# A change to a kernel

A Trainium2 kernel in raw Bass. Each change is traced through the code before it is run; then its result is given, and at the end why.

## The inputs

From the reference program:

~~~python
D_MODEL = 1024
BATCH = 1
SEQ = 512
DEPTH = 1
D_MIX = D_MODEL
D_A = D_MIX // 2
D_B = D_MIX - D_A
CHUNK = 128
H_A = 4
HD_A = D_A // H_A
H_B = 4
HD_B = D_B // H_B
CONV_W = 31
D_FF = 4 * D_MODEL
IN_COLS = 2 * D_A + 2 * D_B
EPS = 1e-6
HEAD_DIM = 64
DSA_HEADS = 8
DIFF_HEADS = 4
DIFF_DIM = 64
IDX_HEADS = 8
IDX_DIM = 64
TOPK_MAX = 256
D_FF_2 = 4 * D_MODEL
ROPE_THETA = 10000.0
Q_BLOCK = 128
NEG = -1e30
DSA_W = DSA_HEADS * HEAD_DIM
DIFF_W = DIFF_HEADS * 2 * DIFF_DIM
MIX_W = DSA_W + DIFF_W
IN_SIZES = (DSA_W, DSA_W, DSA_W,
            IDX_HEADS * IDX_DIM, IDX_DIM, IDX_HEADS,
            DIFF_W, DIFF_W, DIFF_W)
IN_COLS_2 = int(sum(IN_SIZES))
SPLIT_POINTS = tuple(int(v) for v in np.cumsum(IN_SIZES)[:-1])
f32 = jnp.float32
_drawn_inputs = setup_inputs
def setup_inputs(seed=0):
    out = dict(first_inputs(seed))
    for name, value in second_inputs(seed + 1).items():
        if name != "x":
            out[name + "_2"] = value
    return out
def setup_inputs(seed=0):
    import zlib
    import numpy as np
    out = dict(_drawn_inputs(seed))
    spreads = {}
    factors = {'sgu_ln_g': 9.54,
     'sgu_ln_b': 23.607,
     'conv_ln_b': 3.391,
     'g_post_mix_2': 3.989,
     'g_pre_mlp_2': 12.617,
     'g_post_mlp_2': 45.136,
     'g_diff_sub_2': 12.129,
     'lambda_q1_2': 43.528,
     'lambda_k1_2': 200.0,
     'lambda_q2_2': 2.781,
     'sgu_b': 3.059}
    for name, (base, spread) in spreads.items():
        noise = np.random.default_rng([zlib.crc32(name.encode()), seed]).standard_normal(out[name].shape)
        drawn = base * np.exp(spread * noise) if base else spread * noise
        out[name] = __import__('jax').numpy.asarray(drawn.astype(out[name].dtype))
    for name, factor in factors.items():
        out[name] = (out[name] * factor).astype(out[name].dtype)
    return out
~~~

## The kernel

This version passes the check below. Parts that the changes do not touch are left out, as marked.

~~~python
from contextlib import ExitStack
import math
import numpy as np
import concourse.bass as bass
from concourse import mybir
F32 = mybir.dt.float32
F32R = mybir.dt.float32r
ALU = mybir.AluOpType
ACT = mybir.ActivationFunctionType
P = 128
D = 1024
S = 512
KT = D // P
TB = S // P
FF = 4 * D
FT = FF // P
FH = FT // 2
TAPS = 31
# ... lines 19 to 22 left out
DIFF_HEADS = 4
EPS = 1e-6
NEG = -1e30
TAKEN = -3e38
LAM_INIT = 0.8 - 0.6 * math.exp(0.0)
# ... lines 28 to 33 stand in the diff
C_OUT1 = C_U + 4
C_FF1 = C_OUT1 + 8
C_IDXK = C_FF1 + 4 * FH
C_QI = C_IDXK + 1
C_QD = C_QI + 4
C_KD = C_QD + 4
C_VD = C_KD + 4
C_VA = C_VD + 4
C_QA = C_VA + 4
# ... lines 43 to 46 left out
E_V, E_U, E_OUT1 = 8, 12, 16
E_FF1 = E_OUT1 + 16
E_P2 = E_FF1 + 2 * FH
E_VD = E_P2 + 13
E_VA = E_VD + 4
E_QA = E_VA + 4
E_OUT2 = E_QA + 8
E_FF2 = E_OUT2 + 8
# ... lines 55 to 61 stand in the diff
    return False, (n - DIFF_TILES) // TB, n % TB
def score_tile(n):
    return 2 * n if n < DIFF_TILES else DIFF_TILES + n
COLS = {}
_at = 0
for _name, _n in (("norm1", 8), ("norm2", 8), ("final", 8), ("pre_mix", 8), ("post_mix", 8),
                  ("pre_mlp", 8), ("post_mlp", 8), ("conv_b", 4), ("conv_g", 4), ("conv_lb", 4),
# ... lines 69 to 72 left out
ROW_LNG, ROW_LNB, ROW_BS, ROW_LAM = 0, S, 2 * S, 3 * S
NROWS = 3 * S + 4 * HD
def build(nc, a):
    ctx = ExitStack()
    with ctx:
# ... lines 78 to 86 left out
        def sem(name):
            return ctx.enter_context(nc.semaphore(name))
        x = sb("x", [P, KT, S])
        xh = sb("xh", [P, KT, S], F32R)
        xl = sb("xl", [P, KT, S], F32R)
        raw = [sb(f"raw{i}", [P, 1024]) for i in range(SLOTS)]
        wh = [sb(f"wh{i}", [P, 1024], F32R) for i in range(SLOTS)]
        wl = [sb(f"wl{i}", [P, 1024], F32R) for i in range(SLOTS)]
        uh_at = place[0]
        uh = sb("uh", [P, FH, S], F32R)
        ul_at = place[0]
        ul = sb("ul", [P, FH, S], F32R)
        ident = sb("ident", [P, P])
        ones = sb("ones", [P, P])
        center = sb("center", [P, P])
        mask = sb("mask", [P, S])
        inv = sb("inv", [P, 2])
        eps = sb("eps", [P, 1])
        cols = sb("cols", [P, NCOLS])
        rb = sb("rb", [P, S])
        ss = sb("ss", [P, S])
        sq = [sb(f"sq{i}", [P, S]) for i in range(2)]
# ... lines 109 to 113 left out
        tmp = [sb(f"tmp{i}", [P, S]) for i in range(4)]
        tmb = [sb(f"tmb{i}", [P, S]) for i in range(4)]
# ... lines 116 to 127 left out
        conv_a = at("conv_a", [P, 2, S], F32, ul_at + half)
        conv_o = at("conv_o", [P, 2, S], F32, ul_at + half + 4096)
# ... lines 130 to 134 left out
        ka = at("ka", [P, 4, S], F32, uh_at)
        qd = at("qd", [P, 4, S], F32, uh_at + 8192)
        kd = at("kd", [P, 4, S], F32, uh_at + 16384)
        qa = at("qa", [P, 4, S], F32, uh_at + 24576)
        va = at("va", [P, TB, 512], F32, ul_at)
        vd = at("vd", [P, TB, 512], F32, ul_at + 8192)
        ropey = at("ropey", [P, 2, 2, S], F32, ul_at + 16384)
# ... lines 142 to 146 left out
        cosr = at("cosr", [P, S], F32, behind + 10240)
        sinr = at("sinr", [P, S], F32, behind + 12288)
# ... lines 149 to 155 left out
        bank = [ctx.enter_context(nc.psum_tensor(f"bank{i}", [P, S], F32)) for i in range(8)]
        NB = bank[7]
        x_loaded = [sem(f"x_loaded{k}") for k in range(KT)]
        cols_loaded, rows_loaded, sguw_loaded, tables_loaded = (
            sem("cols_loaded"), sem("rows_loaded"), sem("sguw_loaded"), sem("tables_loaded"))
        raw_loaded = [sem(f"raw_loaded{i}") for i in range(SLOTS)]
        high_ready, split_ready, chunk_done = sem("high_ready"), sem("split_ready"), sem("chunk_done")
        slot_open = sem("slot_open")
        consts_ready, sguw_masked = sem("consts_ready"), sem("sguw_masked")
        sums_done, sd_ready, diag_ready, bc_done, bc_used = (
            sem("sums_done"), sem("sd_ready"), sem("diag_ready"), sem("bc_done"), sem("bc_used"))
# ... lines 167 to 174 stand in the diff
            sem("u_ready"), sem("v_stats"), sem("v_std"), sem("v_factor"), sem("v_normed"), sem("v_done"))
        mixed, mix_used = sem("mixed"), sem("mix_used")
        mixa_high, mixa_low, mixb_high, mixb_low = (
            sem("mixa_high"), sem("mixa_low"), sem("mixb_high"), sem("mixb_low"))
        square_ready, uh_ready, ul_ready = sem("square_ready"), sem("uh_ready"), sem("ul_ready")
        natural_done = sem("natural_done")
        gain_ready, second_mean, lam_dots, x3_ready = (
            sem("gain_ready"), sem("second_mean"), sem("lam_dots"), sem("x3_ready"))
        tables_scaled, rope_step, rope_ready = sem("tables_scaled"), sem("rope_step"), sem("rope_ready")
        rope_moved = [sem("rope_moved_even"), sem("rope_moved_odd")]
        ki_ready, ki_moved, wi_transposed, wnat_ready = (
            sem("ki_ready"), sem("ki_moved"), sem("wi_transposed"), sem("wnat_ready"))
        logit_done, relu_out, score_step, top_step = (
            sem("logit_done"), sem("relu_out"), sem("score_step"), sem("top_step"))
        scores_done, shifted, exp_done, probs_ready, turned, pT_ready, pv_done, o_kept = (
# ... lines 190 to 196 stand in the diff
        @block.sync
# ... lines 198 to 206 stand in the diff
                    sp.dma_start(raw[c][:], stream[bass.ds(i * SLOTS + c, 1), :, :].rearrange("a p n -> (a p) n")
                                 ).then_inc(raw_loaded[c], 16)
# ... lines 209 to 217 stand in the diff
            nc.gpsimd.memset(ident[:], 0.0).then_inc(consts_ready, 1)
            nc.gpsimd.memset(mask[:], 0.0).then_inc(consts_ready, 1)
            nc.gpsimd.memset(center[:], -1.0 / P).then_inc(consts_ready, 1)
            pool.wait_ge(consts_ready, 3)
# ... lines 222 to 228 left out
            nc.gpsimd.memset(inv[:, 0:1], 1.0 / D).then_inc(consts_ready, 1)
# ... lines 230 to 245 left out
            def split_rounds(first, last):
                with pool.Fori(first, last) as i:
                    for c in range(SLOTS):
# ... lines 249 to 252 left out
                        pool.wait_ge(high_ready, i * SLOTS + (c + 1))
                        low(c)
            split_rounds(1, C_FF2 // SLOTS + 1)
            pool.wait_ge(bc_used, 13)
            pool.wait_ge(evacuated, E_FF2)
            pool.wait_ge(y_scaled, 1)
            for k in range(1, KT):
                nc.gpsimd.tensor_tensor(y[:, k], y[:, k], rb[:], ALU.mult).then_inc(y_scaled, 1)
            split_rounds(C_FF2 // SLOTS + 1, CHUNKS // SLOTS)
            for n in range(CHUNKS // SLOTS * SLOTS, CHUNKS):
                pool.wait_ge(raw_loaded[n % SLOTS], 16 * (n // SLOTS + 1))
                pool.wait_ge(chunk_done, n - SLOTS + 1)
# ... lines 265 to 270 stand in the diff
            def three(out, wh_, wl_, mh, ml, start, stop):
                mm(out, wh_, mh, start=start, stop=False)
                mm(out, wh_, ml, start=False, stop=False)
                return mm(out, wl_, mh, start=False, stop=stop)
            def chunk_transposed(s, out, mh, ml, operand=None, tiles0=0, start=True, stop=True, halfway=None):
                for k in range(8):
                    if operand is not None:
                        pe.wait_ge(operand[0], operand[1] + k + 1)
                    ks = slice(k * P, k * P + P)
                    last = three(out, wh[s][:, ks], wl[s][:, ks], mh[:, tiles0 + k], ml[:, tiles0 + k],
                                 start and k == 0, stop and k == 7)
                    if k == 3 and halfway is not None:
                        halfway()
                last.then_inc(chunk_done, 1)
            def group_natural(n0, b0, before, between=()):
                for j in range(4):
                    s = (n0 + j) % SLOTS
                    pe.wait_ge(split_ready, n0 + j + 1)
                    for t in range(TB):
                        out = bank[(b0 + t) % 4][:]
                        ts = slice(t * P, t * P + P)
                        if j == 0:
                            pe.wait_ge(evacuated, before + t + 1)
                        for kk in range(2):
                            k = 2 * j + kk
                            ws = slice(kk * 512, kk * 512 + 512)
                            mm(out, xh[:, k, ts], wh[s][:, ws], start=k == 0, stop=False)
                            mm(out, xh[:, k, ts], wl[s][:, ws], start=False, stop=False)
                            last = mm(out, xl[:, k, ts], wh[s][:, ws], start=False, stop=k == 7)
                        if j == 3 and t < 3:
                            last.then_inc(natural_done, 1)
# ... lines 302 to 309 stand in the diff
                        s = (n0 + c) % SLOTS
                        if k == 0:
                            pe.wait_ge(split_ready, n0 + c + 1)
                            if evacuated_before is not None:
                                pe.wait_ge(evacuated, evacuated_before + c + 1)
                        last = three(bank[b][:], wh[s][:, ks], wl[s][:, ks], xh[:, k], xl[:, k], k == 0, k == 7)
                        if k == 7:
                            last.then_inc(chunk_done, 1)
            def norm_sums(i, src, which, ready, count, src2=None):
                if i >= 1:
                    pe.wait_ge(bc_used, i)
                pe.wait_ge(ready, count)
                for t in range(TB):
                    last = mm(NB[:, t:t + 1], src[:, t * P:t * P + P], inv[:, which:which + 1], start=True, stop=True)
                if src2 is not None:
                    for t in range(TB):
                        last = mm(NB[:, 4 + t:5 + t], src2[:, t * P:t * P + P], inv[:, which:which + 1],
                                  start=True, stop=True)
                last.then_inc(sums_done, 1)
            def norm_spread(i):
                pe.wait_ge(diag_ready, i + 1)
                mm(NB[:], ones[:], diag[:].rearrange("p a b -> p (a b)"), start=True, stop=True).then_inc(bc_done, 1)
# ... lines 332 to 339 stand in the diff
                    pe.wait_ge(v_done, TB)
                if h >= 2:
                    pe.wait_ge(mix_used, h - 1)
                out = bank[5 + h % 2]
                for c in range(TB):
                    mm(out[:, c * P:c * P + P], vg[:, c, h * P:h * P + P], sguw[:, h], start=True, stop=False)
                    last = mm(out[:, c * P:c * P + P], ones[0:1, :], rows[0:1, ROW_BS + h * P:ROW_BS + h * P + P],
# ... lines 347 to 365 stand in the diff
                pe.wait_ge(evacuated, n - 3)
                chunk_transposed(n % SLOTS, bank[m][:], xh, xl)
                if m == 0:
                    norm_sums(2, sq[1], 1, head_sq, 2)
                if m == 1:
                    norm_spread(2)
                if m == 2:
                    pe.wait_ge(rows_loaded, 16)
                    mix_tokens(0)
# ... lines 375 to 403 stand in the diff
                    first = 0
# ... lines 405 to 421 stand in the diff
                            pe.wait_ge(split_ready, r * 4 + (up0 + c + 1))
                            pe.wait_ge(evacuated, r * 4 + (e0 + h * FH + c - 3))
                            chunk_transposed((up0 + c) % SLOTS, bank[c][:], xh, xl)
                    dn0 = up0 + FH
                    for c in range(4):
                        o, kk = divmod(c, 2)
                        pe.wait_ge(split_ready, dn0 + c + 1)
                        if kk == 0 and down0 + 8 * h:
                            pe.wait_ge(down_out, down0 + 8 * h + o - 1)
                        chunk_transposed((dn0 + c) % SLOTS, bank[4 + o][:], uh, ul, tiles0=8 * kk,
                                         operand=(ul_ready, ul0 + h * FH + 8 * kk) if o == 0 else None,
# ... lines 433 to 471 left out
            for t in range(TB):
                last = nc.tensor.transpose(bank[6][:, t * 32:t * 32 + 32], tmp[3][64:96, t * P:t * P + P],
# ... lines 474 to 483 left out
            def scores(n):
                diff, h, tb = tile_of(n)
                N = (tb + 1) * P
                if n == 0:
                    for half_moved in rope_moved:
                        pe.wait_ge(half_moved, 16 * 8 * 3)
                    pe.wait_ge(relu_out, 24)
                if n == DIFF_TILES:
                    for half_moved in rope_moved:
                        pe.wait_ge(half_moved, 16 * 8 * 5)
                q, k = (qd, kd) if diff else (qa, ka)
                for g in ((2 * h, 2 * h + 1) if diff else (h,)):
                    i = score_tile(n) + (g % 2 if diff else 0)
                    if i >= 2:
                        pe.wait_ge(shifted, i - 1)
                    r = slice(64 * (g % 2), 64 * (g % 2) + 64)
                    mm(bank[4 + i % 2][:, 0:N], q[r, g // 2, tb * P:tb * P + P], k[r, g // 2, 0:N],
                       start=True, stop=True).then_inc(scores_done, 1)
            def turn(n):
# ... lines 503 to 509 left out
                for j in range(tb + 1):
                    last = nc.tensor.transpose(out[:, j * P:j * P + P], probs[2 * (n % 3)][:, j * P:j * P + P], ident[:])
                last.then_inc(turned, 1)
            def values(n):
# ... lines 514 to 518 left out
                else:
# ... lines 520 to 524 left out
                    elif tb == 0 and h % 2 == 0 and h:
                        pe.wait_ge(xl_ready, 3 * KT + 4 + pair - 1)
                pe.wait_ge(pT_ready, n + 1)
                for j in range(tb + 1):
                    last = mm(out[:, tb * P:tb * P + P], v[:, j, cs], pT[n % 2][:, j * P:j * P + P],
# ... lines 530 to 537 stand in the diff
                    values(n - 1)
                if n % 4 == 1 and 1 <= n // 4 <= DIFF_HEADS:
                    h = n // 4 - 1
                    norm_sums(8 + h, sq[h % 2], 1, head_sq, 5 + h)
                if n % 4 == 3 and 1 <= n // 4 <= DIFF_HEADS:
                    norm_spread(8 + n // 4 - 1)
# ... lines 544 to 546 left out
            for c, steps in enumerate(STEPS_AFTER):
                pe.wait_ge(split_ready, C_QA + c + 1)
                pe.wait_ge(evacuated, E_QA + max(c - 2, 0))
# ... lines 550 to 555 left out
            for m in range(8):
                n = C_OUT2 + m
                pe.wait_ge(split_ready, n + 1)
                if m >= 4:
                    pe.wait_ge(evacuated, E_OUT2 + m - 3)
                for k in range(8):
                    kt = (k + 4) % 8
                    if m == 0 and k >= 4:
                        pe.wait_ge(xl_ready, 3 * KT + 4 + kt + 1)
                    ks = slice(kt * P, kt * P + P)
                    last = three(bank[m % 4][:], wh[n % SLOTS][:, ks], wl[n % SLOTS][:, ks], xh[:, kt], xl[:, kt],
                                 k == 0, k == 7)
                last.then_inc(chunk_done, 1)
# ... lines 569 to 575 stand in the diff
            A = nc.scalar.activation
            act.dma_start(cols[:], a["cols"]).then_inc(cols_loaded, 16)
# ... lines 578 to 585 stand in the diff
                i = squares[0]
                if i >= 2:
                    act.wait_ge(sq_added, i - 1)
                A(sq[i % 2][:], src, ACT.Square, scale=scale).then_inc(sq_ready, 1)
                squares[0] += 1
            act.wait_ge(cols_loaded, 16)
            act.wait_ge(consts_ready, 11)
            for k in range(KT):
                act.wait_ge(x_loaded[k], 16)
                A(xh[:, k], x[:, k], ACT.Copy, scale=col("norm1", k)).then_inc(xh_ready, 1)
# ... lines 596 to 698 left out
            def move_rope(g, dst, m):
                act.wait_ge(rope_ready, g + 1)
                for hh in range(4):
                    for part in range(2):
                        p0 = 64 * (hh % 2) + 32 * part
                        act.dma_start(dst[p0:p0 + 32, 2 * m + hh // 2], ropey[32 * hh:32 * hh + 32, g % 2, part]
                                      ).then_inc(rope_moved[g % 2], 16)
# ... lines 706 to 768 left out
            def step(n):
                if 0 <= n < TILES:
                    keep_turned(n)
                if n + 2 < TILES:
                    exp(n + 2)
                if n % 4 == 0 and 1 <= n // 4 <= DIFF_HEADS:
                    keep_output(n // 4 - 1)
                if n % 4 == 1 and 1 <= n // 4 <= DIFF_HEADS:
                    norm_sd(8 + n // 4 - 1)
                if DIFF_TILES + 2 <= n < DIFF_TILES + 6:
                    h = n - DIFF_TILES - 2
                    act.wait_ge(chunk_done, C_OUT2)
                    act.wait_ge(bc_used, 9 + h)
                    A(xh[:, 4 + h], kept[h][:], ACT.Copy).then_inc(xh_ready, 1)
                if n > DIFF_TILES and n % 8 == 0:
                    pair = (n - DIFF_TILES) // 8 - 1
                    act.wait_ge(pv_done, n)
                    A(xh[:, pair], bank[(1, 6)[pair % 2]][:], ACT.Copy).then_inc(xh_ready, 1)
            step(-2)
            step(-1)
            n = 0
            for c, steps in enumerate(STEPS_AFTER):
# ... lines 791 to 800 stand in the diff
                act.wait_ge(chunk_done, C_OUT2 + k + 1)
                if k == 0:
                    act.wait_ge(sums_done, 11)
                    act.wait_ge(top_step, 6 * TOPK // 8 + 3)
# ... lines 805 to 811 stand in the diff
                square(x[:, k])
            norm_sd(13)
            norm_rb(13, rb)
            hidden(E_FF2, 2 * FH)
# ... lines 816 to 823 stand in the diff
            chain = [0]
            def link(ins):
                chain[0] += 1
                ins.then_inc(dve_chain, 1)
                dve.wait_ge(dve_chain, chain[0])
            def mul(out, p, q):
                return V.tensor_tensor(out, p, q, ALU.mult)
            squares = [0]
            lows = [0]
            def add_square(acc, first):
                i = squares[0]
                dve.wait_ge(sq_ready, i + 1)
                if first:
                    V.tensor_copy(acc[:], sq[i % 2][:]).then_inc(sq_added, 1)
                else:
                    dve.wait_ge(sq_added, i)
                    V.tensor_tensor(acc[:], acc[:], sq[i % 2][:], ALU.add).then_inc(sq_added, 1)
                squares[0] += 1
# ... lines 842 to 880 left out
            def conv(taps):
                for i in range(steps[0], steps[0] + taps):
                    j, t = divmod(i, TAPS)
                    if t == 0:
                        dve.wait_ge(glu_ready, j + 1)
                        if j >= 2:
                            dve.wait_ge(centered, j - 1)
                    acc = (conv_o if t % 2 else conv_a)[:, j % 2]
                    src = gpad[:, j, t:t + S]
                    w = col("conv_w", j * TAPS + t)
                    if t == 0:
                        ins = V.tensor_scalar(acc, src, w, col("conv_b", j), ALU.mult, ALU.add)
                    elif t == 1:
                        ins = V.tensor_scalar(acc, src, w, None, ALU.mult)
                    else:
# ... lines 896 to 905 stand in the diff
                dve.wait_ge(evacuated, E_U)
                if j >= 2:
                    dve.wait_ge(u_ready, j - 1)
                else:
                    dve.wait_ge(sig_ready, 4)
                mul(tmp[j % 2][:], bank[j % 4][:], rb[:]).then_inc(evacuated, 1)
            def head_scale(h):
                dve.wait_ge(bc_done, h + 2)
                if h >= 2:
                    dve.wait_ge(silu_ready, h - 1)
                mul(tmp[2 + h % 2][:], cm[:, h % 2], NB[:]).then_inc(bc_used, 1)
# ... lines 917 to 942 left out
            def out1(k, side):
                dve.wait_ge(chunk_done, C_OUT1 + 4 * side + k // 2 + 1)
                if side:
                    dve.wait_ge(evacuated, E_OUT1 + KT)
                V.tensor_tensor(x[:, k], bank[k % 4][:], x[:, k], ALU.add).then_inc(evacuated, 1)
# ... lines 948 to 1085 left out
            mul(cosr[:], cosr[:], rb[:]).then_inc(tables_scaled, 1)
            mul(sinr[:], sinr[:], rb[:]).then_inc(tables_scaled, 1)
            dve.wait_ge(tables_scaled, 2)
            dve.wait_ge(lam_dots, 2)
            dve.wait_ge(chunk_done, C_IDXK + 1)
            b0 = bank[0]
            link(mul(tmp[0][0:32, :], b0[0:32, :], cosr[0:32, :]))
            link(mul(tmp[1][0:32, :], b0[32:64, :], sinr[0:32, :]))
            link(V.tensor_tensor(tmb[0][0:32, :], tmp[0][0:32, :], tmp[1][0:32, :], ALU.subtract))
            link(mul(tmp[0][0:32, :], b0[32:64, :], cosr[0:32, :]))
            link(mul(tmp[1][0:32, :], b0[0:32, :], sinr[0:32, :]))
# ... lines 1097 to 1125 stand in the diff
                    N = (tb + 1) * P
                    dve.wait_ge(relu_out, i + 1)
                    w = wnat[:, tb, h:h + 1]
                    if h == 0:
                        dve.wait_ge(wnat_ready, 1)
                        ins = V.tensor_scalar(work[:, tb, 0:N], relus[i % 4][:, 0:N], w, None, ALU.mult)
# ... lines 1132 to 1175 left out
            def shift(n):
# ... lines 1177 to 1181 left out
                for e in range(2 if diff else 1):
# ... lines 1183 to 1185 left out
                    V.tensor_tensor_reduce(out=probs[slot][:, 0:N], in0=bank[4 + i % 2][:, 0:N], in1=m,
                                           scale=-ATT_SCALE, scalar=3e38, op0=ALU.add, op1=ALU.min,
# ... lines 1188 to 1207 left out
            def step(n):
                if 0 <= n < TILES:
                    normalise(n)
                if n + 2 < TILES:
                    shift(n + 2)
                if n % 4 == 2 and 1 <= n // 4 <= DIFF_HEADS:
                    norm_diag(8 + n // 4 - 1)
                if n % 4 == 0 and 2 <= n // 4 <= DIFF_HEADS + 1:
                    h = n // 4 - 2
                    dve.wait_ge(bc_done, 9 + h)
                    V.scalar_tensor_tensor(out=kept[h][:], in0=kept[h][:], scalar=diff_gain[:], in1=NB[:],
                                           op0=ALU.mult, op1=ALU.mult).then_inc(bc_used, 1)
                if DIFF_TILES + 3 <= n < DIFF_TILES + 7:
                    h = n - DIFF_TILES - 3
                    dve.wait_ge(bc_used, 9 + h)
                    low_of(4 + h, kept[h][:])
                if n > DIFF_TILES + 8 and n % 8 == 1:
                    pair = (n - DIFF_TILES) // 8 - 1
                    low_of(pair, bank[(1, 6)[pair % 2]][:])
            step(-2)
            step(-1)
            n = 0
            for c, steps in enumerate(STEPS_AFTER):
# ... lines 1231 to 1239 stand in the diff
                    for tb in range(1, TB):
                        N = (tb + 1) * P
                        V.tensor_scalar(work[:, tb, 0:N], work[:, tb, 0:N], TAKEN / 2, NEG, ALU.is_gt, ALU.mult
                                        ).then_inc(top_step, 1)
                    dve.wait_ge(top_step, marks[0] + 3)
            for m in range(n, TILES + 1):
                step(m)
            low_of(3, bank[6][:])
# ... lines 1248 to 1256 stand in the diff
                if k:
                    low_part(k - 1, x[:, k - 1], col("pre_mlp", k - 1))
                    add_square(ss, k == 1)
            dve.wait_ge(x4_step, KT)
            low_part(KT - 1, x[:, KT - 1], col("pre_mlp", KT - 1))
            add_square(ss, False)
            norm_diag(13)
            dve.wait_ge(bc_used, 14)
            hidden(0, E_FF2, 2 * FH, C_FF2)
            down_loop(C_FF2 + FH, y, False, 16)
            hidden(1, E_FF2, 2 * FH, C_FF2 + 2 * FH)
            for k in range(KT):
# ... lines 1269 to 1282 stand in the diff
    f = {k: np.asarray(v) for k, v in inputs.items()}
    f32 = np.float32
    def columns(v):
        return np.reshape(v, (-1, P)).T
# ... lines 1287 to 1335 left out
~~~

## The check

Each version is built for the chip and then run in the instruction-level simulator with its race detector on. The run must end, and the outputs must be finite and agree with the reference within bounds. A version can fail by a data race, a semaphore race, a deadlock, NaN or inf, wrong values, a read of memory that it has not written, or a refusal by the build. The simulator fills memory that was never written with NaN and refuses most reads of bytes that still belong to an earlier tile.

## Change 1, to the kernel above

~~~diff
--- before.py
+++ after.py
@@ -28,6 +28,7 @@
 IDX_SCALE = (8 ** -0.5) * (64 ** -0.5)
 ATT_SCALE = 64 ** -0.5
 SLOTS = 4
+POOL_TILES = 2
 C_GLU = 0
 C_V = C_GLU + 8
 C_U = C_V + 4
@@ -55,7 +56,6 @@
 DIFF_TILES = DIFF_HEADS * TB
 TILES = DIFF_TILES + HEADS * TB
 STEPS_AFTER = (2, 1, 2, 1, 2, 1, 1, 1)
-ROPE_AFTER = {1: 6, 3: 7, 5: 8, 7: 9}
 def tile_of(n):
     if n < DIFF_TILES:
         return True, n // TB, n % TB
@@ -167,8 +167,7 @@
         xh_ready, xl_ready, sq_ready, sq_added = sem("xh_ready"), sem("xl_ready"), sem("sq_ready"), sem("sq_added")
         evacuated, down_out = sem("evacuated"), sem("down_out")
         dve_chain = sem("dve_chain")
-        sig_ready, glu_ready, conv_step, conv_ready = (
-            sem("sig_ready"), sem("glu_ready"), sem("conv_step"), sem("conv_ready"))
+        sig_ready, glu_ready, conv_step = sem("sig_ready"), sem("glu_ready"), sem("conv_step")
         centered, cm_ready, head_sq, silu_ready = (
             sem("centered"), sem("cm_ready"), sem("head_sq"), sem("silu_ready"))
         u_ready, v_stats, v_std, v_factor, v_normed, v_done = (
@@ -190,7 +189,8 @@
             sem("scores_done"), sem("shifted"), sem("exp_done"), sem("probs_ready"), sem("turned"),
             sem("pT_ready"), sem("pv_done"), sem("o_kept"))
         lam_exp, nlam_ready = sem("lam_exp"), sem("nlam_ready")
-        y_scaled, x4_step, stored = sem("y_scaled"), sem("x4_step"), sem("stored")
+        y_scaled, y_gained, x4_step = sem("y_scaled"), sem("y_gained"), sem("x4_step")
+        result_step, pool_result, stored = sem("result_step"), sem("pool_result"), sem("stored")
         def col(name, k, n=1):
             return cols[:, COLS[name] + k:COLS[name] + k + n]
         block = ctx.enter_context(nc.Block())
@@ -198,9 +198,10 @@
         def _(sp):
             stream = a["wstream"]
             for k in range(KT):
+                for c in {0: (0,), 1: (1,), 7: (2,)}.get(k, ()):
+                    sp.dma_start(raw[c][:], stream[c]).then_inc(raw_loaded[c], 16)
                 sp.dma_start(x[:, k], a["xT"][k]).then_inc(x_loaded[k], 16)
-                for c in {0: (0,), 2: (1,), 7: (2, 3)}.get(k, ()):
-                    sp.dma_start(raw[c][:], stream[c]).then_inc(raw_loaded[c], 16)
+            sp.dma_start(raw[3][:], stream[3]).then_inc(raw_loaded[3], 16)
             with sp.Fori(1, CHUNKS // SLOTS) as i:
                 for c in range(SLOTS):
                     sp.wait_ge(split_ready, i * SLOTS + (c - SLOTS + 1))
@@ -209,9 +210,14 @@
             for n in range(CHUNKS // SLOTS * SLOTS, CHUNKS):
                 sp.wait_ge(split_ready, n - SLOTS + 1)
                 sp.dma_start(raw[n % SLOTS][:], stream[n]).then_inc(raw_loaded[n % SLOTS], 16)
-            for k in range(KT):
-                sp.wait_ge(x4_step, KT + 2 * k + 2)
+            vector_tiles = KT - POOL_TILES
+            for k in range(vector_tiles):
+                sp.wait_ge(result_step, 2 * (k - k % 2) + 3 + k % 2)
                 sp.dma_start(a["out"][k], x[:, k]).then_inc(stored, 16)
+                if k % 3 == 2:
+                    j = k // 3
+                    sp.wait_ge(pool_result, 2 * j + 2)
+                    sp.dma_start(a["out"][vector_tiles + j], x[:, vector_tiles + j]).then_inc(stored, 16)
             sp.wait_ge(stored, 16 * KT)
         @block.gpsimd
         def _(pool):
@@ -265,6 +271,12 @@
                 high(n % SLOTS)
                 pool.wait_ge(high_ready, n + 1)
                 low(n % SLOTS)
+            pool.wait_ge(bc_used, 15)
+            for j in range(POOL_TILES):
+                k = KT - POOL_TILES + j
+                nc.gpsimd.tensor_tensor(y[:, k], y[:, k], rb[:], ALU.mult).then_inc(pool_result, 1)
+                pool.wait_ge(pool_result, 2 * j + 1)
+                nc.gpsimd.tensor_tensor(x[:, k], x[:, k], y[:, k], ALU.add).then_inc(pool_result, 1)
         @block.tensor
         def _(pe):
             mm = nc.tensor.matmul
@@ -302,8 +314,10 @@
                     last.then_inc(chunk_done, 1)
                     for stage in between[j:j + 1]:
                         stage()
-            def several(n0, banks, operand, evacuated_before=None):
+            def several(n0, banks, operand, norm_at, norm, evacuated_before=None):
                 for k in range(8):
+                    if k == norm_at:
+                        norm()
                     pe.wait_ge(operand[0], operand[1] + k + 1)
                     ks = slice(k * P, k * P + P)
                     for c, b in enumerate(banks):
@@ -332,8 +346,9 @@
             def conv_center(h):
                 if h:
                     pe.wait_ge(cm_ready, h)
-                pe.wait_ge(conv_ready, h + 1)
-                mm(bank[4][:], center[:], conv_a[:, h % 2], start=True, stop=True).then_inc(centered, 1)
+                pe.wait_ge(conv_step, (h + 1) * TAPS)
+                mm(bank[4][:], center[:], conv_a[:, h % 2], start=True, stop=False)
+                mm(bank[4][:], center[:], conv_o[:, h % 2], start=False, stop=True).then_inc(centered, 1)
             def mix_tokens(h):
                 if h == 0:
                     pe.wait_ge(sguw_masked, 1)
@@ -347,19 +362,17 @@
                               start=False, stop=True)
                 last.then_inc(mixed, 1)
             pe.wait_ge(consts_ready, 11)
-            several(C_GLU, (0, 1), (xl_ready, 0))
-            norm_sums(0, ss, 0, sq_added, KT)
+            several(C_GLU, (0, 1), (xl_ready, 0), 7, lambda: norm_sums(0, ss, 0, sq_added, KT))
+            norm_spread(0)
             for n in range(C_GLU + 2, C_V):
                 pe.wait_ge(split_ready, n + 1)
                 if n >= 4:
                     pe.wait_ge(evacuated, n - 3)
-                chunk_transposed(n % SLOTS, bank[n % 4][:], xh, xl,
-                                 halfway=(lambda: norm_spread(0)) if n == C_GLU + 2 else None)
-                if n == C_GLU + 6:
+                chunk_transposed(n % SLOTS, bank[n % 4][:], xh, xl)
+                if n == C_GLU + 7:
                     conv_center(0)
-            norm_sums(1, sq[0], 1, head_sq, 1)
-            group_natural(C_V, 0, E_V - 4, between=(lambda: norm_spread(1), lambda: None, lambda: None,
-                                                    lambda: conv_center(1)))
+            group_natural(C_V, 0, E_V - 4, between=(lambda: norm_sums(1, sq[0], 1, head_sq, 1), lambda: norm_spread(1),
+                                                    lambda: None, lambda: conv_center(1)))
             for m in range(4):
                 n = C_U + m
                 pe.wait_ge(split_ready, n + 1)
@@ -375,29 +388,37 @@
                     mix_tokens(1)
             mix_tokens(2)
             mix_tokens(3)
-            for side in range(2):
-                for m in range(4):
-                    n = C_OUT1 + 4 * side + m
-                    pe.wait_ge(split_ready, n + 1)
-                    for o in range(2):
-                        used = E_OUT1 + 8 * side + 2 * m + o
+            def out1(side, m, ks):
+                n = C_OUT1 + 4 * side + m
+                pe.wait_ge(split_ready, n + 1)
+                for o in range(2):
+                    used = E_OUT1 + 8 * side + 2 * m + o
+                    if ks[0] == 0:
                         pe.wait_ge(evacuated, used - 3)
-                        for k in range(4):
-                            pe.wait_ge((mixa_low, mixb_low)[side], k + 1)
-                            ws = slice(k * 256 + o * P, k * 256 + o * P + P)
-                            last = three(bank[used % 4][:], wh[n % SLOTS][:, ws], wl[n % SLOTS][:, ws],
-                                         uh[:, 4 * side + k], ul[:, 4 * side + k], k == 0, k == 3)
+                    for k in ks:
+                        pe.wait_ge((mixa_low, mixb_low)[side], k + 1)
+                        ws = slice(k * 256 + o * P, k * 256 + o * P + P)
+                        last = three(bank[used % 4][:], wh[n % SLOTS][:, ws], wl[n % SLOTS][:, ws],
+                                     uh[:, 4 * side + k], ul[:, 4 * side + k], k == 0, k == 3)
+                if ks[-1] == 3:
                     last.then_inc(chunk_done, 1)
-                    if side == 0 and m == 0:
-                        conv_center(2)
-                    if side == 0 and m == 1:
-                        norm_sums(3, sq[0], 1, head_sq, 3)
-                    if side == 0 and m == 2:
-                        norm_spread(3)
-                    if side == 0 and m == 3:
-                        conv_center(3)
-                        norm_sums(4, sq[1], 1, head_sq, 4)
-                        norm_spread(4)
+            for m in range(4):
+                out1(0, m, range(4))
+                if m == 0:
+                    conv_center(2)
+                if m == 1:
+                    norm_sums(3, sq[0], 1, head_sq, 3)
+                if m == 2:
+                    norm_spread(3)
+            conv_center(3)
+            out1(1, 0, range(3))
+            norm_sums(4, sq[1], 1, head_sq, 4)
+            out1(1, 1, range(3))
+            norm_spread(4)
+            for m in range(2):
+                out1(1, m, range(3, 4))
+            for m in range(2, 4):
+                out1(1, m, range(4))
             def feed_forward(c0, e0, down0, xl0, ul0, i, squares, together):
                 for h in range(2):
                     up0 = c0 + 2 * FH * h
@@ -405,17 +426,17 @@
                     if h == 0:
                         first = 1
                         if together:
-                            several(up0, (0, 1, 2), (xl_ready, xl0), evacuated_before=e0 - 4)
+                            several(up0, (0, 1, 2), (xl_ready, xl0), 7, lambda: norm_sums(i, ss, 0, sq_added, squares),
+                                    evacuated_before=e0 - 4)
                         for c in range(3 if together else 0, 4):
                             pe.wait_ge(split_ready, up0 + c + 1)
                             pe.wait_ge(evacuated, e0 + c - 3)
                             chunk_transposed((up0 + c) % SLOTS, bank[c][:], xh, xl,
                                              operand=(xl_ready, xl0) if c == 0 else None,
-                                             halfway=(lambda: norm_sums(i, ss, 0, sq_added, squares))
-                                             if together else None)
+                                             halfway=(lambda: norm_spread(i)) if together else None)
                             if c == 0:
                                 norm_sums(i, ss, 0, sq_added, squares)
-                            if c == 1 or together:
+                            if c == 1:
                                 norm_spread(i)
                     with pe.Fori(first, FH // 4) as r:
                         for c in range(4):
@@ -530,8 +551,10 @@
                               start=j == 0, stop=j == tb)
                 last.then_inc(pv_done, 1)
             def step(n):
-                if n + 2 < TILES:
+                if n + 2 <= DIFF_TILES:
                     scores(n + 2)
+                if DIFF_TILES < n + 3 < TILES:
+                    scores(n + 3)
                 if 0 <= n < TILES:
                     turn(n)
                 if n >= 1:
@@ -569,7 +592,14 @@
             norm_sums(12, ss, 0, sq_added, 5 * KT)
             norm_spread(12)
             feed_forward(C_FF2, E_FF2, 16, 4 * KT, 2 * FH, 13, 6 * KT, True)
-            norm_sums(14, ss, 0, sq_added, 7 * KT)
+            pe.wait_ge(bc_used, 14)
+            pe.wait_ge(sq_added, 7 * KT - 1)
+            pe.wait_ge(sq_ready, 7 * KT)
+            for t in range(TB):
+                ts = slice(t * P, t * P + P)
+                mm(NB[:, t:t + 1], ss[:, ts], inv[:, 0:1], start=True, stop=False)
+                last = mm(NB[:, t:t + 1], sq[1][:, ts], inv[:, 0:1], start=False, stop=True)
+            last.then_inc(sums_done, 1)
             norm_spread(14)
         @block.scalar
         def _(act):
@@ -578,8 +608,10 @@
             def norm_sd(i):
                 act.wait_ge(sums_done, i + 1 if i < 7 else i)
                 A(sd[:, 0:TB], NB[:, 0:TB], ACT.Sqrt, bias=eps[:]).then_inc(sd_ready, 1)
-            def norm_rb(i, out):
+            def norm_rb(i, out, first=None):
                 act.wait_ge(bc_done, i + 1)
+                if first is not None:
+                    act.wait_ge(*first)
                 A(out[:], NB[:], ACT.Copy).then_inc(bc_used, 1)
             squares = [0]
             def square(src, scale=1.0):
@@ -791,10 +823,13 @@
                 for _ in range(steps):
                     step(n)
                     n += 1
-                if c in ROPE_AFTER:
+                if c == 7:
+                    step(n)
+                    n += 1
+                if c % 2:
                     if c == 5:
                         act.wait_ge(logit_done, 24)
-                    move_rope(ROPE_AFTER[c], (qa, ka)[c // 4], c // 2 % 2)
+                    move_rope(6 + c // 2, (qa, ka)[c // 4], c // 2 % 2)
             for m in range(n, TILES + 1):
                 step(m)
             for k in range(KT):
@@ -805,7 +840,7 @@
                 square(bank[k % 4][:])
                 A(y[:, k], bank[k % 4][:], ACT.Copy, scale=col("post_mix", k)).then_inc(evacuated, 1)
             norm_sd(12)
-            norm_rb(12, rb)
+            norm_rb(12, rb, first=(y_scaled, 1))
             for k in range(KT):
                 act.wait_ge(x4_step, k + 1)
                 A(xh[:, k], x[:, k], ACT.Copy, scale=col("pre_mlp", k)).then_inc(xh_ready, 1)
@@ -816,8 +851,11 @@
             for k in range(KT):
                 act.wait_ge(down_out, 24 + k + 1)
                 square(y[:, k])
+                if k < KT - 1:
+                    A(y[:, k], y[:, k], ACT.Copy, scale=col("post_mlp", k)).then_inc(y_gained, 1)
             norm_sd(14)
-            norm_rb(14, rb)
+            A(y[:, KT - 1], y[:, KT - 1], ACT.Copy, scale=col("post_mlp", KT - 1)).then_inc(y_gained, 1)
+            norm_rb(14, rb, first=(result_step, 2))
         @block.vector
         def _(dve):
             V = nc.vector
@@ -896,10 +934,6 @@
                         dve.wait_ge(conv_step, i - 1)
                         ins = V.scalar_tensor_tensor(out=acc, in0=src, scalar=w, in1=acc, op0=ALU.mult, op1=ALU.add)
                     ins.then_inc(conv_step, 1)
-                    if t == TAPS - 1:
-                        dve.wait_ge(conv_step, i + 1)
-                        V.tensor_tensor(conv_a[:, j % 2], conv_a[:, j % 2], conv_o[:, j % 2], ALU.add
-                                        ).then_inc(conv_ready, 1)
                 steps[0] += taps
             def u_scale(j):
                 dve.wait_ge(chunk_done, C_U + j + 1)
@@ -1097,29 +1131,30 @@
             V.tensor_tensor(tmb[1][0:32, :], tmp[0][0:32, :], tmp[1][0:32, :], ALU.add).then_inc(ki_ready, 1)
             V.scalar_tensor_tensor(out=tmp[3][64:96, :], in0=b0[64:96, :], scalar=IDX_SCALE, in1=rb[64:96, :],
                                    op0=ALU.mult, op1=ALU.mult).then_inc(evacuated, 1)
-            def rope(g, n, first, second, out0):
-                t0, t1, t2, t3 = tmp[0], tmp[1], tmp[2], tmb[3]
-                dve.wait_ge(chunk_done, n + 2)
+            def rope_first(g, n, first):
+                dve.wait_ge(chunk_done, n + 1)
                 if g:
                     dve.wait_ge(rope_ready, g)
                 else:
                     dve.wait_ge(ki_ready, 1)
-                mul(t0[:], first[:], cosr[:]).then_inc(rope_step, 1)
-                mul(t3[:], first[:], sinr[:]).then_inc(evacuated, 1)
-                mul(t1[:], second[:], sinr[:]).then_inc(rope_step, 1)
-                mul(t2[:], second[:], cosr[:]).then_inc(evacuated, 1)
+                mul(tmp[0][:], first[:], cosr[:]).then_inc(rope_step, 1)
+                mul(tmb[3][:], first[:], sinr[:]).then_inc(evacuated, 1)
+            def rope_second(g, n, second):
+                dve.wait_ge(chunk_done, n + 2)
+                mul(tmp[1][:], second[:], sinr[:]).then_inc(rope_step, 1)
+                mul(tmp[2][:], second[:], cosr[:]).then_inc(evacuated, 1)
+            def rope_join(g, out0):
                 if g >= 2:
                     dve.wait_ge(rope_moved[g % 2], 128 * (g // 2))
                 dve.wait_ge(rope_step, 3 * g + 2)
-                V.tensor_tensor(ropey[:, g % 2, 0], t0[:], t1[:], ALU.subtract).then_inc(rope_step, 1)
+                V.tensor_tensor(ropey[:, g % 2, 0], tmp[0][:], tmp[1][:], ALU.subtract).then_inc(rope_step, 1)
                 dve.wait_ge(evacuated, out0 + 2)
                 dve.wait_ge(rope_step, 3 * g + 3)
-                V.tensor_tensor(ropey[:, g % 2, 1], t2[:], t3[:], ALU.add).then_inc(rope_ready, 1)
+                V.tensor_tensor(ropey[:, g % 2, 1], tmp[2][:], tmb[3][:], ALU.add).then_inc(rope_ready, 1)
             def early_rope(g):
-                rope(g, C_QI + 2 * g, bank[(2 * g + 1) % 4], bank[(2 * g + 2) % 4], E_P2 + 1 + 2 * g)
-            def late_rope(g):
-                c = 2 * (g - 6)
-                rope(g, C_QA + c, bank[c % 3], bank[(c + 1) % 3], E_QA + c)
+                rope_first(g, C_QI + 2 * g, bank[(2 * g + 1) % 4])
+                rope_second(g, C_QI + 2 * g, bank[(2 * g + 2) % 4])
+                rope_join(g, E_P2 + 1 + 2 * g)
             def index_scores(i0):
                 for i in range(i0, i0 + 4):
                     tb, h = 1 + i // HEADS, i % HEADS
@@ -1231,9 +1266,15 @@
                 for _ in range(steps):
                     step(n)
                     n += 1
-                if c in ROPE_AFTER:
-                    late_rope(ROPE_AFTER[c])
+                g = 6 + c // 2
+                if c % 2:
+                    rope_second(g, C_QA + c - 1, bank[c % 3])
+                    if c == 7:
+                        step(n)
+                        n += 1
+                    rope_join(g, E_QA + c - 1)
                 else:
+                    rope_first(g, C_QA + c, bank[c % 3])
                     top(1)
                 if c == 6:
                     dve.wait_ge(top_step, marks[0])
@@ -1248,9 +1289,9 @@
             for k in range(KT):
                 add_square(ss, k == 0)
             norm_diag(12)
-            dve.wait_ge(bc_used, 13)
+            dve.wait_ge(bc_done, 13)
             dve.wait_ge(evacuated, E_FF2)
-            mul(y[:, 0], y[:, 0], rb[:]).then_inc(y_scaled, 1)
+            mul(y[:, 0], y[:, 0], NB[:]).then_inc(y_scaled, 1)
             for k in range(KT):
                 dve.wait_ge(y_scaled, k + 1)
                 V.tensor_tensor(x[:, k], x[:, k], y[:, k], ALU.add).then_inc(x4_step, 1)
@@ -1269,14 +1310,17 @@
                 down_tile(k, C_FF2 + 3 * FH, y, 24)
                 if k:
                     add_square(ss, k == 1)
-            add_square(ss, False)
             norm_diag(14)
-            dve.wait_ge(bc_used, 15)
-            for k in range(KT):
-                V.scalar_tensor_tensor(out=y[:, k], in0=y[:, k], scalar=col("post_mlp", k), in1=rb[:], op0=ALU.mult,
-                                       op1=ALU.mult).then_inc(x4_step, 1)
-                dve.wait_ge(x4_step, KT + 2 * k + 1)
-                V.tensor_tensor(x[:, k], x[:, k], y[:, k], ALU.add).then_inc(x4_step, 1)
+            dve.wait_ge(bc_done, 15)
+            dve.wait_ge(y_gained, KT)
+            for k in range(0, KT - POOL_TILES, 2):
+                if k == 2:
+                    dve.wait_ge(bc_used, 15)
+                for j in (k, k + 1):
+                    mul(y[:, j], y[:, j], rb[:] if k else NB[:]).then_inc(result_step, 1)
+                for j in (k, k + 1):
+                    dve.wait_ge(result_step, k + j + 1)
+                    V.tensor_tensor(x[:, j], x[:, j], y[:, j], ALU.add).then_inc(result_step, 1)
 def kernel(**inputs):
     import concourse.bacc as bacc
     from concourse.bass_utils import run_bass_kernel_spmd
~~~

### Trace

1. Hunks in order.
 - `POOL_TILES = 2` appears; `ROPE_AFTER` and `conv_ready` go; `y_gained`, `result_step`, `pool_result` appear.
 - SP: the first loads of `raw` and `x` are reordered; output stores wait on the new semaphores.
 - Pool: the final multiply and add for tiles 6 and 7.
 - PE: `several` takes a norm callback; `conv_center` sums `conv_a` and `conv_o` in bank 4; norms 0, 1, 4 and 13 move; `out1` for side 1 is split over k; scores run three tiles ahead; norm 14 reads `ss` plus `sq[1]`.
 - ACT: `norm_rb` gets `first`; y gains are added; one attention step moves.
 - DVE: the conv add is dropped; rope is split in three; norms 12 and 14 read `NB` directly.

2. Conv. Are both halves complete at `pe.wait_ge(conv_step, (h + 1) * TAPS)`? Each tap adds one: h=0 needs 31, h=1 62, h=3 124. Taps 0, 2..30 go to `conv_a`, 1, 3..29 to `conv_o`, and one strict FIFO engine makes all the increments. Reuse at j=2 waits `centered` 1, now raised by the second matmul, which reads `conv_o`; j=3 waits 2. The first matmul has `start=True`, the second adds in the same bank with nothing between. Centering is linear, so the value is unchanged.

3. Norm 0 inside `several`. At k=7 the callback waits `sq_added` 8 and writes NB, bank 7; the open groups are in banks 0 and 1, so no bits of theirs are cleared. The squares need neither `chunk_done`. `norm_spread(0)` follows both chunk increments. SP still loads each of raw 0..3 and x 0..7 once.

4. Norm 1 moves into `between`. After j=0, `norm_sums(1)` waits `head_sq` 1; after j=1 the spread waits `diag_ready` 2; `conv_center(1)` stays after j=3. The j=0 waits are evacuated 5..8. Whether DVE places `norm_diag(1)` before those evacuations is in left-out lines. Nothing printed shows such a cycle.

5. Split `out1`. Side 0 uses counts 16..23. Side 1, m=0 uses 24, 25 (banks 0, 1, waits 21, 22); m=1 uses 26, 27 (banks 2, 3, waits 23, 24). With `range(3)` groups stay open in four distinct banks, and norm 4 uses bank 7. Then `range(3, 4)` adds k=3 with start false, stop true, and raises `chunk_done` once each. Chunks m=0, 1 occupy two distinct slots until then. m=2 waits evacuated 25, 26, after the closing matmuls of m=0.
 Could `norm_spread(4)` now come too late? It stands behind evacuated 24, so DVE must do all eight side-0 evacuations before `head_scale(3)`, and those before 21 and 22 before `norm_diag(4)`. The DVE calling order is left out; this remains the main unseen dependency. `mixb_low` 1..3 concern heads 0..2 and do not need norm 4.

6. Feed-forward. For the second one, norm 13 sums at k=7 wait `bc_used` 13 and `sq_added` 48; DVE reaches the 48th add without any chunk. Chunk c=3 calls `norm_spread(13)` at k=3, once, since `c == 1` is not in its range. The first keeps its calls at c=0 and c=1.

7. Scores. n=-2..14 give tiles 0..16; n=14 also gives 17; n=15 gives 18; n=44 gives 47. None is missed or doubled. Tile 17 is i=33, bank 5, waiting `shifted` 32, which is tile 15's second shift in DVE step 13. Tile 18 is i=34, waiting 33, from DVE step 14. PE step n thus needs DVE step n-1, whose shift needs tile n+1, issued at PE step n-2. No cycle. `scores(16)` still takes the `rope_moved` wait for 640 before 17.

8. Rope. For c=0: `rope_first(6, C_QA, bank[0])` waits `chunk_done` C_QA+1; c=1: second on bank 1 waits C_QA+2, join with `E_QA + 0`. c=7: g=9, bank 1, join waits evacuated E_QA+8. Each g raises `rope_step` three times, so 3g+2 and 3g+3 hold. PE chunk 3 waits evacuated E_QA+1, given by the first half at c=0; chunk 4 gets 2 from c=1.
 The extra step at c=7 is n=11 on both ACT and DVE; both then resume at 12. PE step 11 needs no rope result, so the join cannot be starved. `tmp[0]` and `tmb[3]` now live across `top(1)` and steps; `tmp[1]` and `tmp[2]` across step 11. The printed step code does not write those names, but parts of `normalise`, `top` and the allocations are left out.

9. Norm 12. DVE waits `bc_done` 13 and evacuated `E_FF2`, reads NB, raises `y_scaled` to 1. ACT waits that before its own NB read, so the two readers do not collide, a hazard the PSUM Partial Sum Buffer page of the Trainium skill names even for two reads. Pool adds to `y_scaled` only after seeing 1 and `bc_used` 13.

10. Norm 14. Squares 48..54 go into `ss`; the last is number 55, in `sq[1]`. PE waits `sq_added` 55 and `sq_ready` 56. Each column t does start then accumulate at once; the next `start=True` clears bits, not earlier data, and earlier columns are finished. The bank-wide clear is therefore harmless.

11. Gains. ACT squares y[k], then scales it in place; y[7] after `norm_sd(14)`. Eight increments match `y_gained, KT`. DVE k=0: muls 1, 2 from NB, adds 3, 4; ACT waits `result_step` 2, then reads NB and writes `rb`. DVE k=2 waits `bc_used` 15: muls 5, 6, adds 7, 8. k=4: 9, 10, 11, 12; waits k+j+1 give 9, 10. No circular wait: the k=0 pair does not need `rb`. `tensor_tensor` has only one PSUM input.

12. Pool and stores. Pool waits `bc_used` 15, raised by ACT after both gains, so y[6] and y[7] are ready; all its operands are SBUF. `pool_result` goes 1, 2, 3, 4 with waits 1, 3. SP waits `result_step` 3, 4, 7, 8, 11, 12 for tiles 0..5, and `pool_result` 2 after tile 2, 4 after tile 5. Eight stores make 128.

13. Weighing: no printed line yields a fault. The remaining danger is a DVE order in left-out lines that would deadlock against step 5, or a hidden user of the rope temporaries. The riskiest new access is the NB read shared by DVE and ACT, closed by `norm_rb(14, rb, first=(result_step, 2))`. The forecast is a pass.

Verdict before the run: it passes the check (chance of passing: 77 in 100).

### Result

The version passed the check.

## Why change 1 passed

A near version failed with a data race:

~~~text
PsumBankConflict: PSUM bank conflict (core 0): DVE READ(bank7) and the earlier Activation READ(bank7) both use PSUM bank 7, partitions 0-31, and nothing orders them: the earlier instruction is Activation instruction #442 and engine DVE is only synchronized with Activation instructions through #441.
Prior Instruction I-5395 : ACT Activation wait:S[bc_done]>=13 out=[dt.float32@rb_73_set:[[512, 128], [1, 512]]] in=[dt.float32@bank7_set:[[512, 128], [1, 512]], 0, 1, 0] func=ActivationFunctionType.Copy  update:S[bc_used]++1
[cut]
~~~

From that version to this one (the hunks that bear on the fault; one other is left out):

~~~diff
--- before.py
+++ after.py
@@ -609,6 +609,8 @@
                 act.wait_ge(sums_done, i + 1 if i < 7 else i)
                 A(sd[:, 0:TB], NB[:, 0:TB], ACT.Sqrt, bias=eps[:]).then_inc(sd_ready, 1)
-            def norm_rb(i, out):
+            def norm_rb(i, out, first=None):
                 act.wait_ge(bc_done, i + 1)
+                if first is not None:
+                    act.wait_ge(*first)
                 A(out[:], NB[:], ACT.Copy).then_inc(bc_used, 1)
             squares = [0]
@@ -839,5 +841,5 @@
                 A(y[:, k], bank[k % 4][:], ACT.Copy, scale=col("post_mix", k)).then_inc(evacuated, 1)
             norm_sd(12)
-            norm_rb(12, rb)
+            norm_rb(12, rb, first=(y_scaled, 1))
             for k in range(KT):
                 act.wait_ge(x4_step, k + 1)
@@ -854,5 +856,5 @@
             norm_sd(14)
             A(y[:, KT - 1], y[:, KT - 1], ACT.Copy, scale=col("post_mlp", KT - 1)).then_inc(y_gained, 1)
-            norm_rb(14, rb)
+            norm_rb(14, rb, first=(result_step, 2))
         @block.vector
         def _(dve):
@@ -1312,12 +1314,12 @@
             dve.wait_ge(bc_done, 15)
             dve.wait_ge(y_gained, KT)
-            for k in range(KT - POOL_TILES):
-                mul(y[:, k], y[:, k], NB[:]).then_inc(result_step, 1)
-                if k:
-                    dve.wait_ge(result_step, 2 * k)
-                    V.tensor_tensor(x[:, k - 1], x[:, k - 1], y[:, k - 1], ALU.add).then_inc(result_step, 1)
-            k = KT - POOL_TILES - 1
-            dve.wait_ge(result_step, 2 * k + 1)
-            V.tensor_tensor(x[:, k], x[:, k], y[:, k], ALU.add).then_inc(result_step, 1)
+            for k in range(0, KT - POOL_TILES, 2):
+                if k == 2:
+                    dve.wait_ge(bc_used, 15)
+                for j in (k, k + 1):
+                    mul(y[:, j], y[:, j], rb[:] if k else NB[:]).then_inc(result_step, 1)
+                for j in (k, k + 1):
+                    dve.wait_ge(result_step, k + j + 1)
+                    V.tensor_tensor(x[:, j], x[:, j], y[:, j], ALU.add).then_inc(result_step, 1)
 def kernel(**inputs):
     import concourse.bacc as bacc
~~~

The easiest place to break is the new direct read of bank 7 at norms 12 and 14. `mul(y[:, 0], y[:, 0], NB[:])` on DVE and `A(out[:], NB[:], ACT.Copy)` on ACT both become eligible once the spread matmul raises `bc_done`. That count orders each behind PE, not one behind the other. The PSUM page counts two engines reading one bank and quadrant together as a collision.

Here `norm_rb(12, rb, first=(y_scaled, 1))` holds the ACT copy until the DVE multiply has completed. PE's next use of `NB` waits `bc_used` 13, so it also follows the DVE read.

The near version had plain `norm_rb(12, rb)`. Its message names the ACT Copy with `wait:S[bc_done]>=13` and a DVE READ of bank 7. That count fits norm 12; the DVE instruction is likely the `y[:, 0]` multiply, since the message does not print it.

Norm 14 had the same gap: six `NB` multiplies beside plain `norm_rb(14, rb)`. No separate run shows that pair failing (not run). In the passing version only tiles 0 and 1 read `NB`, ACT waits `result_step` 2, and tiles 2 to 5 read `rb` after `bc_used` 15.

The trace in hindsight. The forecast was right. Steps 9 and 11 decided it: they name both shared bank reads and the waits that separate them.

Step 7 is false in "issued at PE step n-2" as a general claim: for n=14 and n=15 the tile needed (15 and 16) is issued at PE step n-1, 13 and 14. It is n-2 only from n=16. No cycle follows either way.

Steps 4, 5 and 8 rested partly on left-out lines: DVE's placing of `norm_diag(1)`, its order around `norm_spread(4)`, and other users of the rope temporaries. The pass settles the deadlock doubts and shows no race on those temporaries in the simulator; it says nothing about the chip.

To carry over. When a change lets a second engine read a PSUM bank directly beside an existing reader, check for a wait between the two readers themselves; a shared wait on the producing matmul does not order them.
